# A change to a kernel

A Trainium2 kernel in Tile. Each change is traced through the code before it is run; then its result is given, and at the end why.

## The inputs

From the reference program:

~~~python
D_MODEL = 1024
BATCH = 1
SEQ = 2048
DEPTH = 2
N_A_LAYERS = DEPTH // 2
N_B_LAYERS = DEPTH - N_A_LAYERS
LRU_WIDTH = D_MODEL * 3 // 2
LRU_BLOCKS = 16
LRU_BLOCK_W = LRU_WIDTH // LRU_BLOCKS
CONV_WIDTH = 4
LRU_C = 8.0
N_Q_HEADS = 16
N_KV_HEADS = 2
GROUP = N_Q_HEADS // N_KV_HEADS
HEAD_DIM = 64
ATT_WIDTH = N_Q_HEADS * HEAD_DIM
WINDOW = 128
BLOCK = 128
EPS = 1e-6
kernel_name = "yoco_rglru_swa_sink_alibi_trunk"
_drawn_inputs = setup_inputs
def setup_inputs(seed: int = 0) -> dict:
    key = jax.random.key(seed)
    ks = jax.random.split(key, 20)
    nA, nB, R, D = N_A_LAYERS, N_B_LAYERS, LRU_WIDTH, D_MODEL
    f32 = jnp.float32
    nrm = lambda k, shape, s: jax.random.normal(k, shape, f32) * s
    x = jax.random.normal(ks[0], (BATCH, SEQ, D), f32)
    a_norm_g = 1.0 + nrm(ks[1], (nA, D), 0.02)
    a_w_in = nrm(ks[2], (nA, D, 2 * R), D ** -0.5)
    a_conv_w = nrm(ks[3], (nA, CONV_WIDTH, R), CONV_WIDTH ** -0.5)
    a_conv_b = nrm(ks[4], (nA, R), 0.01)
    a_gate_r_w = nrm(ks[5], (nA, LRU_BLOCKS, LRU_BLOCK_W, LRU_BLOCK_W), LRU_BLOCK_W ** -0.5)
    a_gate_r_b = nrm(ks[6], (nA, R), 0.01)
    a_gate_i_w = nrm(ks[7], (nA, LRU_BLOCKS, LRU_BLOCK_W, LRU_BLOCK_W), LRU_BLOCK_W ** -0.5)
    a_gate_i_b = nrm(ks[8], (nA, R), 0.01)
    a8 = jax.random.uniform(ks[9], (nA, R), f32, 0.9, 0.999)
    a0 = a8 ** (1.0 / LRU_C)
    a_lambda = jnp.log(a0) - jnp.log1p(-a0)
    a_w_out = nrm(ks[10], (nA, R, D), R ** -0.5)
    kv_norm_g = 1.0 + nrm(ks[11], (D,), 0.02)
    w_kv = nrm(ks[12], (D, 2 * N_KV_HEADS * HEAD_DIM), D ** -0.5)
    k_norm_g = 1.0 + nrm(ks[13], (HEAD_DIM,), 0.02)
    b_norm_g = 1.0 + nrm(ks[14], (nB, D), 0.02)
    b_w_in = nrm(ks[15], (nB, D, 2 * ATT_WIDTH), D ** -0.5)
    q_norm_g = 1.0 + nrm(ks[16], (nB, HEAD_DIM), 0.02)
    sinks = nrm(ks[17], (nB, N_Q_HEADS), 0.5)
    b_w_out = nrm(ks[18], (nB, ATT_WIDTH, D), ATT_WIDTH ** -0.5)
    return {"x": x, "a_norm_g": a_norm_g, "a_w_in": a_w_in, "a_conv_w": a_conv_w,
            "a_conv_b": a_conv_b, "a_gate_r_w": a_gate_r_w, "a_gate_r_b": a_gate_r_b,
            "a_gate_i_w": a_gate_i_w, "a_gate_i_b": a_gate_i_b, "a_lambda": a_lambda,
            "a_w_out": a_w_out, "kv_norm_g": kv_norm_g, "w_kv": w_kv, "k_norm_g": k_norm_g,
            "b_norm_g": b_norm_g, "b_w_in": b_w_in, "q_norm_g": q_norm_g, "sinks": sinks,
            "b_w_out": b_w_out}
def setup_inputs(seed=0):
    import zlib
    import numpy as np
    out = dict(_drawn_inputs(seed))
    spreads = {}
    factors = {'a_norm_g': 5.232,
     'a_gate_r_b': 8.0,
     'a_gate_i_b': 8.0,
     'kv_norm_g': 8.0,
     'k_norm_g': 8.0,
     'b_norm_g': 8.0,
     'q_norm_g': 8.0,
     'sinks': 64.0}
    for name, (base, spread) in spreads.items():
        noise = np.random.default_rng([zlib.crc32(name.encode()), seed]).standard_normal(out[name].shape)
        drawn = base * np.exp(spread * noise) if base else spread * noise
        out[name] = __import__('jax').numpy.asarray(drawn.astype(out[name].dtype))
    for name, factor in factors.items():
        out[name] = (out[name] * factor).astype(out[name].dtype)
    return out
~~~

## The kernel

This version passes the check below. Parts that the changes do not touch are left out, as marked.

~~~python
import itertools
import math
from contextlib import ExitStack
import numpy as np
import concourse.bass as bass
import concourse.tile as tile
from concourse import mybir
from concourse.masks import make_identity
from concourse._compat import with_exitstack
F32 = mybir.dt.float32
F16 = mybir.dt.float16
BF16 = mybir.dt.bfloat16
I32 = mybir.dt.int32
U32 = mybir.dt.uint32
AF = mybir.ActivationFunctionType
ALU = mybir.AluOpType
AX = mybir.AxisListType
P = 128
S = 2048
D = 1024
R = 1536
NB = S // P
KD = D // P
KR = R // P
CH = 512
NCH = S // CH
NTRI = 4
# ... lines 28 to 30 left out
GCOLS = 480
# ... lines 32 to 35 left out
LATER = (3, 0, 4)
RANK = (4, 5, 3, 0, 2, 4, 0, 4, 3, 1, 5, 3, 5, 0)
SLACK = 800
TURNED = ((0,), (15,), (14, 15))
LATE5 = 200
LO_POOL = (1, 2)
# ... lines 42 to 47 stand in the diff
RANKA = (2, 6, 6, 4, 5, 6, 2, 3, 4, 4, 6, 6)
FIRST_RANK = (3, 3, 2, 4, 5, 6, 5)
X_RING = (0, 1, 4)
HL_RING = (2, 3, 5)
LN2_15 = 15.0 * math.log(2.0)
ACT_, DVE_, POOL_, SP_, PE_ = range(5)
WAKE = 60
class Flag:
    def __init__(self, plan):
        self.plan, self.t, self.queue = plan, None, []
    def set(self):
        self.t = self.plan.now
        for chain, rank in self.queue:
            self.plan.step(chain, rank, self.t)
class Plan:
    def __init__(self, direct=False, weight=0, table_cost=1280):
        self.now = 0.0
        self.free = [0.0] * 5
# ... lines 66 to 73 left out
    def go(self, chain, rank):
        self.step(chain, rank, self.now + WAKE)
    def step(self, chain, rank, t, e=None):
        now, self.now = self.now, t
        r = next(chain, None)
        while r is not None and not isinstance(r, Flag) and r[0] is None:
            self.n += 1
            self.asks.append((t + r[1], rank, self.n, chain, (None, 0)))
            self.now = now
            return
        if isinstance(r, Flag):
            if r.t is None:
                r.queue.append((chain, rank))
            else:
                self.n += 1
                self.asks.append((max(t, r.t), rank, self.n, chain, (None, 0)))
        elif r is not None:
# ... lines 91 to 93 left out
            self.asks.append((t, rank, self.n, chain, r))
        self.now = now
    def begin(self, ask):
        t, rank, n, chain, r = ask
        e = r[0]
        if e is None:
            return t
        t = max(t, self.free[e])
        if len(r) > 2 and r[2]:
            t = max(t, self.port[DVE_ + POOL_ - e])
# ... lines 104 to 112 left out
    def run(self, streams, slack=0):
        heads = [next(s, None) for s in streams]
        while True:
            pe = self.free[PE_]
            best = None
            for i, h in enumerate(heads):
                if h is not None and all(f.t is not None for f in h[0]):
                    t = max([pe] + [f.t + WAKE + (0 if i else slack) for f in h[0] if f.t + WAKE > pe])
                    if best is None or t < best[0]:
                        best = (t, i)
            ask = min(self.asks, key=self.key, default=None)
            if best is None and ask is None:
                break
            if ask is None or best is not None and best[0] < self.begin(ask) + (ask[4][0] != PE_):
                t, i = best
                self.free[PE_] = t + heads[i][1]
                self.now = self.free[PE_] + (170 if heads[i][1] else 0)
                heads[i] = next(streams[i], None)
                continue
            self.asks.remove(ask)
            t, r = self.begin(ask), ask[4]
            end = t
            if r[0] is not None:
# ... lines 136 to 141 left out
                end += 170 if r[0] == PE_ else WAKE
            self.step(ask[3], ask[1], end, r[0])
        assert all(h is None for h in heads), "the plan is stuck"
@with_exitstack
def trunk(ctx, tc, x, wA, gw, par, gains, woA, wkv, wB, woB, vec, alib, out):
    nc = tc.nc
    act, dve, pool, pe = nc.scalar, nc.vector, nc.gpsimd, nc.tensor
    cp = ctx.enter_context(tc.tile_pool(name="cp", bufs=1))
    wp = ctx.enter_context(tc.tile_pool(name="wp", bufs=1))
    xk = ctx.enter_context(tc.tile_pool(name="xk", bufs=1))
    xpool = ExitStack()
    xp = xpool.enter_context(tc.tile_pool(name="xn", bufs=1))
# ... lines 154 to 160 stand in the diff
    id32 = xp.tile([P, P], F32, name="id32")
    make_identity(nc, id32)
    ones = cp.tile([P, P], F32, name="ones")
    dve.memset(ones, 1.0)
    mhalf = cp.tile([P, HEADS], F32, name="mhalf")
    dve.memset(mhalf, -0.5)
    gain = xp.tile([P, 3 * KD], F32, name="gain")
    nc.scalar.dma_start(gain, gains)
    gabs = xp.tile([P, 3 * KD], F32, name="gabs")
    dve.scalar_tensor_tensor(gabs, gain, -1.0, gain, ALU.mult, ALU.max)
    pr = xp.tile([P, KR, 8], F32, name="pr")
    yD = dr.tile([NB, P, KR, P], F32, name="yD")
    x1D = dr.tile([NB, P, D], F32, name="x1D")
    def pst(shape, dt, tag, name, bufs):
        return psum[0].tile(shape, dt, tag=tag, name=name, bufs=bufs)
    cnt = [0]
    def uniq(s):
# ... lines 178 to 184 stand in the diff
        m1 = xp.tile([n, 1], F32, tag="f2m", name=uniq("f2m"), bufs=2)
        dve.tensor_reduce(m1, tp, AX.X, ALU.max)
        m2 = xp.tile([n, 1], F32, tag="f2n", name=uniq("f2n"), bufs=2)
        dve.tensor_scalar(m2, m1, 1e-30, None, ALU.max)
        m3 = xp.tile([n, 1], F32, tag="f2o", name=uniq("f2o"), bufs=2)
        dve.tensor_scalar(m3.bitcast(U32), m2.bitcast(U32), 0x7F800000, None, ALU.bitwise_and)
        dg = xp.tile([n, n], F32, tag="f2d", name=uniq("f2d"), bufs=2)
# ... lines 192 to 198 stand in the diff
        for _ in range(t1):
            yield 1
        with tc.issue_after(lastmm[0].ins):
            tp = f2_turn(mx, n)
        yield 1
        dg = f2_round(tp, n)
        for _ in range(t2):
            yield 1
        with tc.issue_after(lastmm[0].ins):
            bp = f2_back(dg, n)
        dve.tensor_copy(keep, bp)
    lastmm = [None]
    begun = [0]
    def begin_plan():
        begun[0] = len(nc.cur_bb.bb.instructions)
    def end_plan():
        last = {}
        for ins in list(nc.cur_bb.bb.instructions)[begun[0] :]:
            if ins.engine in last:
                dep = mybir.DependencyInfo(mybir.DependencyClass.NoSync, mybir.DependencyReason.DATA)
                tc.add_manual_dep(ins, last[ins.engine], dep, reason="plan")
            last[ins.engine] = ins.name
    def col(name, n=1):
        return tmp[0].tile([P, n], F32, tag=f"{name}{n}", name=uniq(name), bufs=2)
    def mm(o, lhsT, rhs, start, stop):
        lastmm[0] = pe.matmul(o, lhsT, rhs, start=start, stop=stop, skip_group_check=True)
    cb2 = xp.tile([P, 2], F32, name="cb2")
    cneg = xp.tile([P, KR], F32, name="cneg")
    chalf = xp.tile([P, KR], F32, name="chalf")
    def wtile(name):
        return wp.tile([P, 2, 3072], F16, tag="W", name=name, bufs=4)
    def absmax_rows(src, nk, gcol, dest):
        a = col("amx", nk)
        dve.tensor_reduce(a, src, AX.X, ALU.max, apply_absolute_value=True)
        dve.tensor_tensor(a, a, gabs[:, gcol : gcol + nk], ALU.mult)
        dve.tensor_reduce(dest, a, AX.X, ALU.max)
    def row_scales(nk, gcol, inv):
        gs = col("gs", nk)
        dve.tensor_scalar(gs, gain[:, gcol : gcol + nk], inv, 16384.0, ALU.mult, ALU.mult)
        return gs
    def split_flat(src, scale, hi, lo):
        act.activation(hi, src, AF.Copy, scale=scale)
        dve.scalar_tensor_tensor(lo, src, scale, hi, ALU.mult, ALU.subtract)
    def rstd10(ss, eng):
# ... lines 243 to 246 left out
        r10 = col("r10")
        eng.tensor_scalar(r10, rs, 1024.0, None, ALU.mult)
        return r10
    def normalize(xb, hi, lo, rs=pool):
        ss = col("ss")
        act.activation(lo.bitcast(BF16), xb, AF.Square, accum_out=ss)
        split_flat(xb, rstd10(ss, rs), hi, lo)
    def flip(src, dest):
        nc.sync.dma_start_transpose(dest, src)
    def run_side(side, n, late=0):
        with tc.high_priority(offset=-late):
            for _ in range(n):
                if next(side, None) is None:
                    return
    def drain(g):
        for _ in g or ():
            pass
    PASSES = ((0, 0), (0, 1), (1, 0))
    p1pool = ExitStack()
    p1 = p1pool.enter_context(tc.tile_pool(name="p1", bufs=1, side="right"))
    ymx = xp.tile([P, NCH, KR], F32, name="ymx")
    xnT = [(xk if c > 1 else xp).tile([P, 2 * KD * CH], F16, name=f"xnT{c}") for c in range(NCH)]
    xnV = [t.rearrange("p (w k n) -> p w k n", w=2, k=KD) for t in xnT]
    uhist = xp.tile([P, KR, 3], F32, name="uhist")
    hlast = xp.tile([P, KR], F32, name="hlast")
    pwo = xp.tile([P, 1], F32, name="pwo")
    swo = xp.tile([P, 1], F32, name="swo")
    py, sy, cA = (xp.tile([P, NCH], F32, name=n) for n in ("py", "sy", "cA"))
# ... lines 275 to 281 stand in the diff
        while len(r) >= BUFS[tag] and r[-BUFS[tag]] is not f:
            f = r[-BUFS[tag]]
            yield f
        r.append(flag())
        return r[-1]
    def landing(kb):
        t = max(plan.now + 2300, plan.dma) + kb * 2.7
        plan.dma = t
        return t - plan.now
    def take_p1(tag, shape, dt=F32):
        f = yield from take(tag)
        return f, p1.tile(shape, dt, tag=tag, name=uniq(tag), bufs=BUFS[tag])
    class Fetch:
        def __init__(self, shape, src, rank):
            self.landed = flag()
            plan.go(self.steps(shape, src), rank)
        def steps(self, shape, src):
            self.free = yield from take("st")
            yield SP_, 450
            self.t = p1.tile(shape, F32, tag="st", name=uniq("st"), bufs=BUFS["st"])
            nc.sync.dma_start(self.t, src)
            yield None, landing(P * shape[-1] * (shape[1] if len(shape) > 2 else 1) / 256)
            self.landed.set()
# ... lines 305 to 308 left out
    def floor2_steps(mx, n, keep, slack=300):
        lock = yield from take("f2")
        free = yield from take("tp")
        if slack:
            yield None, slack
        yield PE_, 160
        tp = f2_turn(mx, n)
        yield DVE_, 700
        dg = f2_round(tp, n)
        free.set()
        free = yield from take("tp")
        if slack:
            yield None, slack
        yield PE_, 300
        bp = f2_back(dg, n)
        yield DVE_, 170
        dve.tensor_copy(keep, bp)
        free.set()
        lock.set()
    def max_steps(src, nk, gcol, dest):
        yield DVE_, 1750
        a = col("amx", nk)
        dve.tensor_reduce(a, src, AX.X, ALU.max, apply_absolute_value=True)
        yield DVE_, 180, 1
        dve.tensor_tensor(a, a, gabs[:, gcol : gcol + nk], ALU.mult)
        dve.tensor_reduce(dest, a, AX.X, ALU.max)
    def split_lo(src, scale, hi, lo, done, ns):
        yield DVE_, ns, 1
        dve.scalar_tensor_tensor(lo, src, scale, hi, ALU.mult, ALU.subtract)
        done.set()
    def split_steps(src, scale, hi, lo, hif, lof, ns, rank):
        yield ACT_, ns
        act.activation(hi, src, AF.Copy, scale=scale)
        hif.set()
        plan.go(split_lo(src, scale, hi, lo, lof, ns), rank)
    def split_part_steps(part, W, st, pw, rank):
        yield DVE_, 300, 1
        inv = col("inv")
        dve.reciprocal(inv, pw)
        gs = row_scales(KD, 0, inv)
        wf = yield from take("W")
        w = wtile(uniq("w")).rearrange("p a (k c) -> p a k c", k=KD)
        W["w%d" % part], W["p%d" % part], W["free%d" % part] = w, pw, wf
        hi, lo = [flag() for _ in range(KD)], [flag() for _ in range(KD)]
        W["hi%d" % part], W["lo%d" % part] = hi, lo
        W["set%d" % part].set()
        for k in range(KD):
            yield from split_steps(st[k // 4].t[:, k % 4], gs[:, k : k + 1], w[:, 0, k], w[:, 1, k], hi[k], lo[k], 580, rank)
        for h in range(2):
            yield lo[4 * h + 3]
            st[h].free.set()
    def split_gates_steps(W, load, pw, rank):
        st = load.t
        yield DVE_, 200, 1
        inv = col("inv")
        dve.reciprocal(inv, pw)
        sc = col("gsc")
        dve.tensor_scalar(sc, inv, 16384.0, None, ALU.mult)
        W["freeg"], w = yield from take_p1("gw", [P, 2, 2, GCOLS], F16)
        lo = [flag() for _ in range(2)]
        for i in range(2):
            yield from split_steps(
                st[:, i * GCOLS : (i + 1) * GCOLS], sc, w[:, 0, i], w[:, 1, i], flag(), lo[i], 690, rank
            )
        W["gt"], W["pg"] = w, pw
        yield lo[1]
# ... lines 375 to 381 stand in the diff
        dve.scalar_tensor_tensor(b2, cb2[:, 1:2], 2.0, b1, ALU.mult, ALU.add)
        pb = col("pb")
        dve.tensor_scalar(pb.bitcast(U32), b2.bitcast(U32), 0x7F800000, None, ALU.bitwise_and)
# ... lines 385 to 391 stand in the diff
        dve.tensor_scalar(cw[:, :, 0:4], pr[:, 3 * g : 3 * g + 3, 0:4], cws, None, ALU.mult)
        dve.tensor_scalar(cw[:, :, 4:5], pr[:, 3 * g : 3 * g + 3, 4:5], cbs, None, ALU.mult)
        isig = col("isig")
        dve.tensor_scalar(isig, pb, 2.0**-14, None, ALU.mult)
        W["cw"], W["isig"], W["pb"] = cw, isig, pb
        W["x"].set()
    def scales_g(W):
        rsc = col("rsc")
        dve.tensor_scalar(rsc, W["pb"], W["pg"], 2.0**-28, ALU.mult, ALU.mult)
        gsc = col("gsc2")
        dve.tensor_scalar(gsc, W["p1"], 2.0**-24, None, ALU.mult)
        W["rsc"], W["gsc"] = rsc, gsc
        W["g"].set()
    def weights():
        W = {k: flag() for k in ("set0", "set1", "gates", "x", "g")}
        return W
    WS = [weights() for _ in range(NTRI)]
    unit_f = [flag() for _ in range(NTRI * NCH)]
    def wsrc(g, part, h):
        c0 = part * R + g * 384
        return wA[:, c0 : c0 + 384].rearrange("(k p) c -> p k c", p=P)[:, 4 * h : 4 * h + 4]
    def part_max_steps(st, m):
        mx = col("mx", 2)
        for h in range(2):
            yield st[h].landed
            yield from max_steps(st[h].t, 4, 4 * h, mx[:, h : h + 1])
        yield DVE_, 160
        dve.tensor_reduce(m, mx, AX.X, ALU.max)
    def gates_max_steps(load, m):
        yield load.landed
        yield DVE_, 1150
        dve.tensor_reduce(m, load.t, AX.X, ALU.max, apply_absolute_value=True)
    def prep(g):
        W = WS[g]
        rank = RANKA[9]
        yield unit_f[4 * (g - 1) + PREP_AT[g - 1]]
        st = [Fetch([P, 4, 384], wsrc(g, 0, h), rank) for h in range(2)]
        sg = Fetch([P, 2 * GCOLS], gw[g], rank)
        m = col("m", 2)
        yield from part_max_steps(st, m[:, 0:1])
# ... lines 432 to 437 stand in the diff
        scales_x(g, W)
        yield from split_gates_steps(W, sg, pw[:, 1:2], rank)
        m = col("m")
        yield from part_max_steps(st, m)
        pw = col("pw1")
        yield from floor2_steps(m, 1, pw)
        yield from split_part_steps(1, W, st, pw, rank)
        yield DVE_, 180, 1
        scales_g(W)
    def mm_slot():
        r = rings.setdefault("mm", [])
        f = None
        while len(r) >= BUFS["mm"] and r[-BUFS["mm"]] is not f:
            f = r[-BUFS["mm"]]
            yield [f], 0
        r.append(flag())
        return r[-1]
    def proj(W, part, j, c, name):
        free = yield from mm_slot()
        o = pst([P, CH], F32, "mm", uniq(name), BUFS["mm"])
        w = W["w%d" % part]
        n = 0
        for wi, xi in PASSES:
            f = W["lo%d" % part] if wi else W["hi%d" % part]
            for k0 in range(0, KD, 4):
                yield f[k0 : k0 + 4], 864
                for k in range(k0, k0 + 4):
                    mm(o, w[:, wi, k, j * P : (j + 1) * P], xnV[c][:, xi, k, :], n == 0, n == 3 * KD - 1)
                    n += 1
        return o, free
    def proj_first(W):
        fr = []
        for _ in range(3):
            f = yield from mm_slot()
# ... lines 472 to 492 stand in the diff
            g, c = divmod(u, NCH)
            W = WS[g]
            un = units[u]
            yield [W["set0"]] + xn_f[c], 0
            unit_f[u].set()
            if u == 0:
                o, fr = yield from proj_first(W)
                for j in range(3):
                    plan.go(inx(un, j, o[j], fr[j]), RANKA[0])
# ... lines 502 to 507 left out
            if c == NCH - 1:
                W["free0"].set()
# ... lines 510 to 518 left out
    class Unit:
        def __init__(self, u):
            self.u, (self.g, self.c) = u, divmod(u, NCH)
            self.W = WS[self.g]
            self.b3 = None
            self.xs, self.hls, self.gss, self.qs, self.pg, self.pr = ({} for _ in range(6))
            self.ri, self.rif = [{}, {}], [{}, {}]
            self.xf, self.hf, self.gf, self.qf = ({} for _ in range(4))
            self.conv, self.silu, self.i, self.pg_f, self.pr_f = ([flag() for _ in range(3)] for _ in range(5))
    units = [Unit(u) for u in range(NTRI * NCH)]
    hist_f = [[flag() for _ in range(NCH)] for _ in range(KR)]
    last_f = [[flag() for _ in range(NCH)] for _ in range(KR)]
    y_f = [[flag() for _ in range(NCH)] for _ in range(KR)]
    yD_f = [[flag() for _ in range(NCH)] for _ in range(KR)]
    def history(t, c, u, done):
        yield POOL_, 110, 1
# ... lines 535 to 537 left out
    def inx(un, j, o, free):
        g, c, W = un.g, un.c, un.W
# ... lines 540 to 543 left out
        yield ACT_, 580
        act.copy(u[:, 3:], o)
        hd = flag()
        yield POOL_, 110, 1
# ... lines 548 to 556 left out
        un.xf[j], xc = yield from take_p1("xc", [P, CH])
        cw = W["cw"]
        yield ACT_, 785
        act.activation(xc, o, AF.Identity, bias=cw[:, j, 4:5], scale=cw[:, j, 3:4])
        free.set()
        for d in range(3):
            yield DVE_, 690, 1
            dve.scalar_tensor_tensor(xc, u[:, d : d + CH], cw[:, j, d : d + 1], xc, ALU.mult, ALU.add)
        plan.go(together([hd], uf), 0)
        un.xs[j] = xc
        un.hf[j], hl = yield from take_p1("hl", [P, 2, CH], F16)
        yield ACT_, 620
        act.copy(hl[:, 0], xc)
        if j in LO_POOL:
            yield POOL_, 1100, 1
        else:
            yield DVE_, 690, 1
        (pool if j in LO_POOL else dve).tensor_tensor(hl[:, 1], xc, hl[:, 0], ALU.subtract)
        un.hls[j] = hl
        if un.b3 is None:
            un.b3 = 0
            un.b3f, un.b3 = yield from take_p1("b3", [P, 2, CH], F16)
        while not hasattr(un, "b3f"):
            yield None, 100
        yield SP_, 100
        r = slice(32 * j, 32 * j + 32)
        nc.sync.dma_start(un.b3[r], hl[r])
        yield None, 2100
        un.conv[j].set()
    def gates(un):
        W = un.W
        yield un.conv + [W["gates"], W["g"]], 0
        gt, hls, b3 = W["gt"], un.hls, un.b3
        for w in range(2):
            fr, o = [], []
            for j in range(3):
                f = yield from mm_slot()
                fr.append(f)
                o.append(pst([P, CH], F32, "mm", uniq("pr"), BUFS["mm"]))
# ... lines 596 to 607 stand in the diff
        un.b3f.set()
        if un.c == NCH - 1:
            W["freeg"].set()
    def tables(un):
        W, t0 = un.W, 3 * un.g
        for j in range(3):
# ... lines 614 to 616 left out
            un.gf[j], gs = yield from take_p1("gs", [P, CH])
            yield ACT_, 690, 0, "silu"
            act.activation(gs, o, AF.Silu, scale=W["gsc"])
            free.set()
            un.gss[j] = gs
            un.silu[j].set()
        for w in range(2):
            yield un.pr_f[w]
            o, fr = un.pr[w]
            for j in range(3):
                un.rif[w][j], v = yield from take_p1(f"ri{w}", [P, CH])
                yield ACT_, 780, 0, "sig"
                act.activation(v, o[j], AF.Sigmoid, bias=pr[:, t0 + j, 5 + w : 6 + w], scale=W["rsc"])
                fr[j].set()
# ... lines 631 to 633 left out
        for j in range(3):
            un.qf[j], q = yield from take_p1("q", [P, CH])
            yield ACT_, 725, 0, "sig"
            act.activation(q, ra[j], AF.Tanh, scale=chalf[:, t0 + j : t0 + j + 1])
            un.qs[j] = q
            plan.go(inputs(un, j), RANKA[4])
        for j in range(3):
            yield ACT_, 720, 0, "exp"
            act.activation(ra[j], ra[j], AF.Exp, scale=cneg[:, t0 + j : t0 + j + 1])
        for j in range(3):
            yield ACT_, 630, 0, "sqrt"
# ... lines 645 to 647 left out
        for un in units:
            yield from tables(un)
    def inputs(un, j):
        i = un.ri[1][j]
        yield DVE_, 700, 1
        dve.scalar_tensor_tensor(i, un.xs[j], un.W["isig"], i, ALU.mult, ALU.mult)
        un.xf[j].set()
        un.i[j].set()
    def keep_last(t, c, h, done):
        yield POOL_, 110, 1
# ... lines 658 to 660 left out
    def recur(un, j):
# ... lines 662 to 684 left out
        gs = un.gss[j]
        yield DVE_, 690, 1
        dve.tensor_tensor(gs, h, gs, ALU.mult)
        plan.go(together([hd], hf), 0)
        plan.go(store(un, j, t, gs), RANKA[8])
        yield DVE_, 690
        dve.tensor_reduce(ymx[:, c, t : t + 1], gs, AX.X, ALU.max, apply_absolute_value=True)
        y_f[t][c].set()
    def store(un, j, t, gs):
        c = un.c
        yield POOL_, 640
        pool.dma_start(
            yD[4 * c : 4 * c + 4, :, t, :].rearrange("b p n -> p b n"),
            gs.rearrange("p (b n) -> p b n", n=P),
# ... lines 699 to 703 left out
    xsf = [next(take("W"), None) for _ in range(2)]
    xs_free = rings["W"]
    xs2 = [wtile(f"xs{i}").rearrange("p a c -> p (a c)").bitcast(F32) for i in range(2)]
# ... lines 707 to 709 left out
        landed, free = flag(), flag()
    x_hi, x_lo = ([flag() for _ in range(CH // P)] for _ in range(2))
    xn_f = [[]] + [[flag() for _ in range(CH // P)] for _ in range(NCH - 1)]
    x0_f = [flag() for _ in range(CH // P)]
    xload = [flag() for _ in range(NB - 4)]
    xfree = [flag() for _ in range(NB - 4)]
# ... lines 716 to 721 stand in the diff
        yield None, landing(kb)
# ... lines 723 to 731 stand in the diff
        yield SP_, 600
        nc.sync.dma_start(st3.t, wsrc(0, 1, 0))
        plan.go(arrive(768, st3.landed), 0)
        plan.go(first_others([st3, Fetch([P, 4, 384], wsrc(0, 1, 1), 0)]), FIRST_RANK[1])
    def first_norm(b):
        xb = xb0[b]
        yield x0_f[b]
        f0, hi = yield from take_p1("ri0", [P, D], F16)
        f1, lo = yield from take_p1("ri1", [P, D], F16)
        r10 = yield from norm_steps(xb, lo)
# ... lines 742 to 765 stand in the diff
        yield ACT_, 1250
        ss = xp.tile([P, 1], F32, tag="nss", name=uniq("ss"), bufs=4)
        act.activation(lo.bitcast(BF16), xb, AF.Square, accum_out=ss)
        yield POOL_, 190, 1
        var = xp.tile([P, 1], F32, tag="nvar", name=uniq("var"), bufs=4)
        pool.tensor_scalar(var, ss, 1.0 / D, EPS, ALU.mult, ALU.add)
        yield POOL_, 575
        rs = xp.tile([P, 1], F32, tag="nrs", name=uniq("rs"), bufs=4)
        pool.tensor_tensor(rs, var, mhalf[:, 0:1], ALU.pow)
        yield POOL_, 220, 1
# ... lines 776 to 786 stand in the diff
        yield DVE_, 500, 1
        cabs = xp.tile([P, KR, 5], F32, name="cabs")
        dve.scalar_tensor_tensor(cabs, pr[:, :, 0:5], -1.0, pr[:, :, 0:5], ALU.mult, ALU.max)
        csum = xp.tile([P, KR], F32, name="csum")
        dve.tensor_reduce(csum, cabs[:, :, 0:4], AX.X, ALU.add)
        cmx = xp.tile([P, 2], F32, name="cmx")
# ... lines 793 to 799 stand in the diff
        W = WS[0]
        sg = Fetch([P, 2 * GCOLS], gw[0], FIRST_RANK[1])
        m = col("m", 2)
        yield from part_max_steps(st, m[:, 0:1])
        yield from gates_max_steps(sg, m[:, 1:2])
        pw = col("pw1", 2)
        yield from floor2_steps(m, 2, pw)
        plan.go(first_gates(sg, pw), FIRST_RANK[3])
        yield from split_part_steps(1, W, st, pw[:, 0:1], FIRST_RANK[1])
    def first_gates(sg, pw):
        W = WS[0]
        yield from split_gates_steps(W, sg, pw[:, 1:2], FIRST_RANK[3])
# ... lines 812 to 815 left out
    def decay():
# ... lines 817 to 819 left out
        lamv = pr[:, :, 7]
# ... lines 821 to 823 left out
        yield ACT_, 220, 0, "exp"
# ... lines 825 to 830 left out
        dve.reciprocal(e3, e2)
# ... lines 832 to 849 left out
    def ring_loads():
        for p in range(NB - 4):
# ... lines 852 to 857 left out
            yield SP_, 450
            load_x(1 + p // 4, p % 4, xb0[X_RING[p % 3]])
            plan.go(arrive(512, xload[p]), 0)
    def norm_chain():
        for p in range(NB - 4):
# ... lines 863 to 870 left out
            xb, t = xb0[X_RING[p % 3]], xb0[HL_RING[p % 3]].bitcast(F16)
            hi, lo = t[:, 0:D], t[:, D : 2 * D]
            r10 = yield from norm_steps(xb, lo)
            yield ACT_, 1150
            act.activation(hi, xb, AF.Copy, scale=r10)
            yield DVE_, 1285, 1
            dve.scalar_tensor_tensor(lo, xb, r10, hi, ALU.mult, ALU.subtract)
            xfree[p].set()
            plan.go(norm_flip(p, c, b, t), RANKA[7])
    def norm_flip(p, c, b, t):
        yield SP_, 2000
        flip(t, xnV[c].rearrange("p w k n -> p (w k) n")[:, :, b * P : (b + 1) * P])
# ... lines 883 to 897 left out
    def w_out():
# ... lines 899 to 916 left out
        for k, ld in enumerate(wo_loads(rank)):
            if k % 3 == 0:
                yield from take("W")
                wo.append(wtile(uniq("wo")).rearrange("p a (k c) -> p a k c", k=3))
            yield ld.landed
            w, lo = wo[-1], wo_f[k]
            yield from split_steps(ld.t, swo, w[:, 0, k % 3], w[:, 1, k % 3], flag(), lo, WO_NS, RANKA[10])
            plan.go(together([lo], ld.free), 0)
    def y_scales_steps():
# ... lines 926 to 930 left out
        dve.tensor_reduce(ym, ymx[:, 0:2], AX.X, ALU.max)
        yield from floor2_steps(ym, 2, py[:, 0:2])
# ... lines 933 to 935 left out
        dve.reciprocal(iy, py[:, 0:2])
# ... lines 937 to 946 left out
    def out_loads(b):
        yb, xb, yh = out_views(b)
        nc.sync.dma_start(yb, yD[b].rearrange("p t n -> p (t n)"))
        nc.sync.dma_start(xb, x[b * P : (b + 1) * P, :])
    def out_parts(b):
# ... lines 952 to 956 left out
        yield SP_, 900
        out_loads(b)
        yield None, 5500
        yb, xb, yh = out_views(b)
        sc = sy[:, b // 4 : b // 4 + 1]
        yield ACT_, 1580
        act.activation(yh[0], yb, AF.Copy, scale=sc)
        yield DVE_, 1820, 1
        dve.scalar_tensor_tensor(yh[1], yb, sc, yh[0], ALU.mult, ALU.subtract)
        yparts_f[b].set()
    def out_products(b):
        yb, xb, yh = out_views(b)
        o, fr = [], []
        for lo, hi in ((0, 9), (9, KR)):
            for n in range(2):
                if lo == 0:
                    f = yield from mm_slot()
                    fr.append(f)
                    o.append(pst([P, CH], F32, "mm", uniq("po"), BUFS["mm"]))
                for t in range(lo, hi):
                    yield [yparts_f[b], wo_f[t]], 648
                    for yi, wi in PASSES:
                        mm(
                            o[n],
                            yh[yi][:, t * P : (t + 1) * P],
                            wo[t // 3][:, wi, t % 3, n * CH : (n + 1) * CH],
                            t == 0 and yi == 0 and wi == 0,
                            t == KR - 1 and wi == 1,
                        )
        left = [2]
        for n in range(2):
            plan.go(out_add(b, n, o[n], fr[n], xb, left), RANKA[11])
    def out_add(b, n, o, free, xb, left):
        xs_ = xb[:, n * CH : (n + 1) * CH]
        yield DVE_, 750, 1
        dve.scalar_tensor_tensor(xs_, o, cA[:, b // 4 : b // 4 + 1], xs_, ALU.mult, ALU.add)
        free.set()
        left[0] -= 1
        if left[0] == 0:
            yield POOL_, 640
            pool.dma_start(x1D[b], xb)
# ... lines 998 to 1004 stand in the diff
    plan.go(first_scales(), FIRST_RANK[5])
    plan.go(decay(), FIRST_RANK[6])
    plan.go(ring_loads(), RANKA[7])
    plan.go(norm_chain(), RANKA[7])
    for g in range(1, NTRI):
# ... lines 1010 to 1017 left out
    wq = [bw.tile([P, 2, 2, 2 * D], F16, name=f"wq{i}") for i in range(4)]
    wk = bw.tile([P, 2, KD, 256], F16, name="wk")
    vecs = bw.tile([P, 144], F32, name="vecs")
    xT = [bw.tile([P, 2 * KD, P], F16, name=f"xT{i}") for i in range(2)]
    nc.sync.dma_start(vecs, vec)
    pBs = bw.tile([P, 4], F32, name="pBs")
    pB = {k: pBs[:, i : i + 1] for i, k in enumerate(("kv", "q", "g", "o"))}
    swb = bw.tile([P, 1], F32, name="swb")
    def out_block(b):
        c = b // 4
# ... lines 1028 to 1034 stand in the diff
                for t in range(lo, hi):
                    for yi, wi in PASSES:
                        mm(
                            o[n],
                            yh[yi][:, t * P : (t + 1) * P],
                            wo[t // 3][:, wi, t % 3, n * CH : (n + 1) * CH],
                            t == 0 and yi == 0 and wi == 0,
                            t == KR - 1 and wi == 1,
                        )
                yield 1
        for n in range(2):
            xs_ = xb[:, n * CH : (n + 1) * CH]
            dve.scalar_tensor_tensor(xs_, o[n], cA[:, c : c + 1], xs_, ALU.mult, ALU.add)
        pool.dma_start(x1D[b], xb)
    def ahead(loads, n):
        q, loads = [], list(loads)
        for _ in range(len(loads)):
            while len(q) <= n and loads:
                q.append(loads.pop(0)())
# ... lines 1054 to 1060 left out
        st = bstage().rearrange("p (k c) -> p k c", k=4)
# ... lines 1062 to 1064 left out
        st = bstage()
# ... lines 1066 to 1070 left out
    def prep_B():
# ... lines 1072 to 1074 left out
        for i, st in enumerate(ahead(kv_loads + wB_loads + woB_loads, 3)):
# ... lines 1076 to 1080 left out
            else:
                k, h = ((i - 2) // 2, i % 2) if i < 2 + 2 * KD else (i - 2 - 2 * KD, 2)
                dve.tensor_reduce(mq[:, h, k : k + 1], st, AX.X, ALU.max, apply_absolute_value=True)
            yield 1
        tiles = ahead(kv_loads + wB_loads, 3)
        st = next(tiles)
        dve.tensor_reduce(m4[:, 0:1], mx, AX.X, ALU.max)
        for h in range(2):
            dve.tensor_tensor(mq[:, h], mq[:, h], gabs[:, 2 * KD : 3 * KD], ALU.mult)
        dve.tensor_reduce(m4[:, 1:4], mq, AX.X, ALU.max)
        yield from floor2_apart(m4, 4, pBs, 2, 4)
        inv = col("inv", 4)
        dve.reciprocal(inv, pBs)
        dve.tensor_scalar(swb, inv[:, 3:4], 16384.0, None, ALU.mult)
        gsk = row_scales(KD, KD, inv[:, 0:1])
        gsb = [xp.tile([P, KD], F32, name=f"gsb{h}") for h in range(2)]
        for h in range(2):
            dve.tensor_scalar(gsb[h], gain[:, 2 * KD :], inv[:, h + 1 : h + 2], 16384.0, ALU.mult, ALU.mult)
        for i in range(2 + 2 * KD):
            if i:
                st = next(tiles)
# ... lines 1102 to 1112 left out
    def orow(wi, k):
        i = 2 * (k % 4) + wi
        return xnT[2 + k // 4][:, i * D : (i + 1) * D]
    def ws_load(k):
        st = ws.tile([P, D], F32, tag="ws", name=uniq("ws"), bufs=2)
# ... lines 1118 to 1120 left out
        for k, st in enumerate(ahead([lambda k=k: ws_load(k) for k in range(KD)], 1)):
# ... lines 1122 to 1135 left out
        for _ in out_block(b):
# ... lines 1137 to 1148 left out
    p3 = ctx.enter_context(tc.tile_pool(name="p3", bufs=1, reuse_waits="tile"))
    tmp[0] = p3
# ... lines 1151 to 1164 left out
    dve.tensor_reduce(ggm, gg, AX.X, ALU.max, apply_absolute_value=True)
# ... lines 1166 to 1184 left out
    pool.affine_select(negt, ones, [[1, P]], ALU.is_gt, 0.0, base=0, channel_multiplier=-1)
# ... lines 1186 to 1202 left out
    st = [dict() for _ in range(NB)]
    bsf = lambda n: slice(8 * n, 8 * n + 8)
    flag = lambda: Flag(plan)
    plan = Plan()
# ... lines 1207 to 1215 left out
    def proj3(o, xt, w, n0, n1, nk=KD):
        d = 4 * (n1 - n0) / 2.4
        i = 0
        for xi, wi in PASSES:
# ... lines 1220 to 1227 left out
        free = taken("mm")
# ... lines 1229 to 1234 left out
    def project(b):
        xt = xT[b % 2]
# ... lines 1237 to 1243 left out
    def project_gate(b):
        xt = xT[b % 2]
# ... lines 1246 to 1287 left out
        left, free = [4], None
# ... lines 1289 to 1366 left out
        for _, f in due:
# ... lines 1368 to 1374 left out
    def turn(src, dest, n, engine, done):
        free = None
# ... lines 1377 to 1379 left out
        free = taken("s")
        tp = pst([P, KD, P], F16, "s", uniq("tp"), 3)
# ... lines 1382 to 1393 left out
    def fetch_chain(b):
# ... lines 1395 to 1397 left out
        xb = p3.tile([P, D], F32, tag="x1", name=uniq("x1"), bufs=4)
# ... lines 1399 to 1402 left out
    def norm_chain():
        for b in range(1, NB):
            yield F["x1"][b]
            xb = st[b]["x1"]
            hi, lo = xhl[:, 0:D], xhl[:, D : 2 * D]
# ... lines 1408 to 1417 left out
            r10 = col("r10")
# ... lines 1419 to 1573 left out
    def softmax(b, n):
# ... lines 1575 to 1582 left out
        for h in range(8 * n, 8 * n + 8):
            yield ACT_, 480, 0, "exp"
            act.activation(
# ... lines 1586 to 1589 left out
                scale=ssc[:, h : h + 1],
# ... lines 1591 to 1651 left out
    def gate_chain(b, i):
# ... lines 1653 to 1655 left out
        y, gs = yS, d["gs"]
# ... lines 1657 to 1663 left out
        dve.tensor_reduce(ya, yi, AX.X, ALU.max, apply_absolute_value=True)
# ... lines 1665 to 1734 left out
def _layout(inputs):
    f = lambda n: np.ascontiguousarray(np.asarray(inputs[n]), dtype=np.float32)
    wr, wi = f("a_gate_r_w")[0], f("a_gate_i_w")[0]
    gw = np.zeros((NTRI, P, 2, GCOLS), np.float32)
# ... lines 1739 to 1780 left out
def kernel(**inputs):
# ... lines 1782 to 1785 left out
    for name, a in _layout(inputs).items():
        a = np.ascontiguousarray(a)
        arrays[f"in_{name}_dram"] = a
        args.append(
            nc.dram_tensor(f"in_{name}_dram", a.shape, mybir.dt.from_np(a.dtype), kind="ExternalInput").ap()
        )
    for i, (shape, dtype) in enumerate(_OUTS):
        dt = mybir.dt.from_np(np.dtype(dtype))
        args.append(nc.dram_tensor(f"out_{i}_dram", shape, dt, kind="ExternalOutput").ap())
# ... lines 1795 to 1798 left out
~~~

## The check

Each version is built for the chip and then run in the instruction-level simulator with its race detector on. The run must end, and the outputs must be finite and agree with the reference within bounds. A version can fail by a data race, a semaphore race, a deadlock, NaN or inf, wrong values, a read of memory that it has not written, or a refusal by the build. The simulator fills memory that was never written with NaN and refuses most reads of bytes that still belong to an earlier tile. Tile gives a tile its slot at its first write; tiles of one tag take their slots in the order in which the code first writes them, while other ready work may be reordered; a deadlock over slots is found when the kernel is built.

## Change 1, to the kernel above

~~~diff
--- before.py
+++ after.py
@@ -42,6 +42,8 @@
 PREP_AT = (2, 1, 0, 3)
 FIRST = ((0, 1), (1, 2), (2, 4))
 OUT_PLANNED = 2
+MM_A, TP_A = 7, 1
+BY_PE, BY_POOL = (0, 1), (0,)
 WEIGHT = 30
 TABLE = 0
 WO_NS = 1200
@@ -154,7 +156,6 @@
     tmp = [xp]
     dr = ctx.enter_context(tc.tile_pool(name="dr", bufs=1, space=bass.MemoryType.DRAM))
     psA = ExitStack()
-    tpb = [2]
     psum = [psA.enter_context(tc.tile_pool(name="psA", bufs=1, space=bass.MemoryType.PSUM))]
     id16 = cp.tile([P, P], F16, name="id16")
     make_identity(nc, id16)
@@ -178,7 +179,7 @@
         cnt[0] += 1
         return f"{s}_{cnt[0]}"
     def f2_turn(mx, n):
-        tp = pst([n, P], F32, "tp", uniq("f2t"), 2)
+        tp = pst([n, P], F32, "tp", uniq("f2t"), TP_A)
         pe.transpose(tp, mx, id32)
         return tp
     def f2_round(tp, n):
@@ -192,7 +193,7 @@
         dve.tensor_scalar(dg, id32[:n, :n], m3, None, ALU.mult)
         return dg
     def f2_back(dg, n):
-        bp = pst([P, n], F32, "tp", uniq("f2b"), 2)
+        bp = pst([P, n], F32, "tp", uniq("f2b"), TP_A)
         pe.matmul(bp, ones[:n, :], dg, start=True, stop=True)
         return bp
     def floor2_apart(mx, n, keep, t1, t2):
@@ -275,7 +276,7 @@
     plan = Plan(True, WEIGHT, TABLE)
     flag = lambda: Flag(plan)
     rings = {}
-    BUFS = dict(W=4, st=3, mm=6, tp=2, u=3, xc=4, hl=4, b3=2, gs=4, ri0=4, ri1=4, q=3, h=2, gw=2, f2=1)
+    BUFS = dict(W=4, st=3, mm=MM_A, tp=TP_A, u=3, xc=4, hl=4, b3=2, gs=4, ri0=4, ri1=4, q=3, h=2, gw=2, f2=1)
     def take(tag):
         r = rings.setdefault(tag, [])
         f = None
@@ -375,7 +376,7 @@
         load.free.set()
         W["gates"].set()
     def scales_x(g, W):
-        px = W["p0"]
+        px = W["px"]
         b1 = col("b1")
         dve.tensor_scalar(b1, px, cb2[:, 0:1], 4096.0, ALU.mult, ALU.mult)
         b2 = col("b2")
@@ -385,7 +386,7 @@
         ipb = col("ipb")
         dve.reciprocal(ipb, pb)
         cws = col("cws")
-        dve.tensor_scalar(cws, ipb, px, 1.0 / 1024.0, ALU.mult, ALU.mult)
+        dve.tensor_scalar(cws, ipb, W["p0"], 1.0 / 1024.0, ALU.mult, ALU.mult)
         cbs = col("cbs")
         dve.tensor_scalar(cbs, ipb, 16384.0, None, ALU.mult)
         cw = xp.tile([P, 3, 5], F32, tag="cwS", name=uniq("cwS"), bufs=2)
@@ -432,6 +433,7 @@
         yield from gates_max_steps(sg, m[:, 1:2])
         pw = col("pw0", 2)
         yield from floor2_steps(m, 2, pw)
+        W["px"] = pw[:, 0:1]
         yield from split_part_steps(0, W, st, pw[:, 0:1], rank)
         st = [Fetch([P, 4, 384], wsrc(g, 1, h), rank) for h in range(2)]
         yield DVE_, 900, 1
@@ -472,21 +474,27 @@
             fr.append(f)
         o = [pst([P, CH], F32, "mm", uniq("pu"), BUFS["mm"]) for _ in range(3)]
         w = W["w0"]
-        for i, (b0, b1) in enumerate(FIRST):
+        todo = [[b, n, 0] for b in FIRST for n in range(len(PASSES))]
+        begun = False
+        while todo:
+            for it in todo:
+                (b0, b1), n, k = it
+                wi, xi = PASSES[n]
+                need = [(x_lo if xi else x_hi)[b] for b in range(b0, b1)] + [W["lo0" if wi else "hi0"][k]]
+                if all(f.t is not None and f.t <= plan.now - 100 for f in need):
+                    break
+            else:
+                yield [], 40
+                continue
             cs = slice(b0 * P, b1 * P)
-            d = max(65, (b1 - b0) * P / 2.4)
-            for n, (wi, xi) in enumerate(PASSES):
-                for k in range(KD):
-                    need = [(x_lo if xi else x_hi)[b] for b in range(b0, b1)] + [W["lo0" if wi else "hi0"][k]]
-                    yield need, 3 * d
-                    for j in range(3):
-                        mm(
-                            o[j][:, cs],
-                            w[:, wi, k, j * P : (j + 1) * P],
-                            xnV[0][:, xi, k, cs],
-                            i == 0 and n == 0 and k == 0,
-                            n == 2 and k == KD - 1,
-                        )
+            yield [], 3 * max(62, (b1 - b0) * P / 2.4)
+            it[2] += 1
+            if it[2] == KD:
+                todo.remove(it)
+            last = not any(t[0] == (b0, b1) for t in todo)
+            for j in range(3):
+                mm(o[j][:, cs], w[:, wi, k, j * P : (j + 1) * P], xnV[0][:, xi, k, cs], not begun, last)
+            begun = True
         return o, fr
     def products():
         for u in range(NTRI * NCH):
@@ -596,12 +604,14 @@
                 yield [], 648
                 for n, (wi, xi) in enumerate(PASSES):
                     mm(o[j], gt[:, wi, w, j * P : (j + 1) * P], hls[j][:, xi], n == 0, False)
-            yield [], 670
+            un.pr[w] = o, fr
+        for w in range(2):
+            yield [], (740, 670)[w]
             for n, (wi, xi) in enumerate(PASSES):
                 for j in range(3):
                     r = slice(32 * j, 32 * j + 32)
-                    mm(o[j][r], gt[0:96, wi, w, 384 + 32 * j : 416 + 32 * j], b3[0:96, xi], False, n == 2)
-            un.pr[w] = o, fr
+                    o = un.pr[w][0][j]
+                    mm(o[r], gt[0:96, wi, w, 384 + 32 * j : 416 + 32 * j], b3[0:96, xi], False, n == 2)
             un.pr_f[w].set()
         for j in range(3):
             un.hf[j].set()
@@ -716,6 +726,7 @@
     hlfree = [flag() for _ in range(NB - 4)]
     x0free = [flag() for _ in range(CH // P)]
     par_f, decay_f = flag(), flag()
+    w0_f, w0_st, w0_lo, px_f = [flag() for _ in range(4)], [], [flag() for _ in range(KD)], flag()
     def load_x(c, b, dst):
         nc.sync.dma_start(dst, x[c * CH + b * P : c * CH + (b + 1) * P, :])
     def arrive(kb, f):
@@ -723,9 +734,18 @@
         f.set()
     def first_loads():
         for b in range(CH // P):
-            yield SP_, 450
+            yield SP_, 500
             load_x(0, b, xb0[b])
             plan.go(arrive(512, x0_f[b]), 0)
+            if b == 0:
+                for h in range(2):
+                    t = p1.tile([P, 4, 384], F32, tag="st", name=uniq("st"), bufs=BUFS["st"])
+                    for i in range(2):
+                        yield SP_, 500
+                        nc.sync.dma_start(t[:, 2 * i : 2 * i + 2], wsrc(0, 0, h)[:, 2 * i : 2 * i + 2])
+                        plan.go(arrive(384, w0_f[2 * h + i]), 0)
+                    next(take("st"), None)
+                    w0_st.append(t)
         yield SP_, 450
         nc.sync.dma_start(pr, par.rearrange("p (t c) -> p t c", c=8))
         plan.go(arrive(48, par_f), 0)
@@ -742,24 +762,32 @@
         yield ACT_, 1150
         act.activation(hi, xb, AF.Copy, scale=r10)
         plan.go(first_turn(b, 0, hi, f0), FIRST_RANK[2])
-        yield DVE_, 1285, 1
-        dve.scalar_tensor_tensor(lo, xb, r10, hi, ALU.mult, ALU.subtract)
+        if b in BY_POOL:
+            yield POOL_, 2200, 1
+        else:
+            yield DVE_, 1285, 1
+        (pool if b in BY_POOL else dve).scalar_tensor_tensor(lo, xb, r10, hi, ALU.mult, ALU.subtract)
         x0free[b].set()
         plan.go(first_turn(b, 1, lo, f1), FIRST_RANK[2])
     def first_turn(b, w, src, fl):
-        free = yield from take("tp")
-        tp = pst([P, KD, P], F16, "tp", uniq("xt"), BUFS["tp"])
-        yield PE_, 620
-        for k in range(KD):
-            pe.transpose(tp[:, k], src[:, k * P : (k + 1) * P], id16)
         dest = xnV[0][:, w, :, b * P : (b + 1) * P]
-        if w == 0:
-            yield ACT_, 1000
-            act.copy(dest, tp)
+        if b not in BY_PE:
+            yield SP_, 1900
+            flip(src, dest)
+            yield None, 2500
         else:
-            yield DVE_, 690
-            dve.tensor_copy(dest, tp)
-        free.set()
+            free = yield from take("mm")
+            tp = pst([P, KD, P], F16, "mm", uniq("xt"), BUFS["mm"])
+            yield PE_, 620
+            for k in range(KD):
+                pe.transpose(tp[:, k], src[:, k * P : (k + 1) * P], id16)
+            if w == 0:
+                yield ACT_, 1000
+                act.copy(dest, tp)
+            else:
+                yield DVE_, 690
+                dve.tensor_copy(dest, tp)
+            free.set()
         fl.set()
         (x_lo if w else x_hi)[b].set()
     def norm_steps(xb, lo):
@@ -776,11 +804,53 @@
         r10 = xp.tile([P, 1], F32, tag="nr10", name=uniq("r10"), bufs=4)
         pool.tensor_scalar(r10, rs, 1024.0, None, ALU.mult)
         return r10
-    def first_weights(st):
-        m0, pw0 = col("m"), col("pw0")
-        yield from part_max_steps(st, m0)
-        yield from floor2_steps(m0, 1, pw0, 0)
-        yield from split_part_steps(0, WS[0], st, pw0, FIRST_RANK[0])
+    def first_weights():
+        W = WS[0]
+        a = col("amx", KD)
+        for q in range(4):
+            yield w0_f[q]
+            yield DVE_, 930
+            dve.tensor_reduce(
+                a[:, 2 * q : 2 * q + 2], w0_st[q // 2][:, 2 * (q % 2) : 2 * (q % 2) + 2], AX.X, ALU.max, apply_absolute_value=True
+            )
+        yield DVE_, 360, 1
+        dve.tensor_tensor(a, a, gabs[:, 0:KD], ALU.mult)
+        m0 = col("m0")
+        dve.tensor_reduce(m0, a, AX.X, ALU.max)
+        free = yield from take("tp")
+        yield PE_, 300
+        tot = pst([P, 1], F32, "tp", uniq("tot"), TP_A)
+        pe.matmul(tot, ones, m0, start=True, stop=True)
+        yield DVE_, 800, 1
+        t = col("tot")
+        dve.tensor_scalar(t, tot, 1e-30, None, ALU.max)
+        free.set()
+        p0 = col("pw0f")
+        dve.tensor_scalar(p0.bitcast(U32), t.bitcast(U32), 0x7F800000, None, ALU.bitwise_and)
+        inv = col("inv")
+        dve.reciprocal(inv, p0)
+        gs = row_scales(KD, 0, inv)
+        next(take("W"), None)
+        wf = rings["W"][-1]
+        w = wtile(uniq("w")).rearrange("p a (k c) -> p a k c", k=KD)
+        W["w0"], W["p0"], W["free0"] = w, p0, wf
+        hi = [flag() for _ in range(KD)]
+        W["hi0"], W["lo0"] = hi, w0_lo
+        W["set0"].set()
+        for k in range(KD):
+            yield DVE_, 320, 1
+            dve.tensor_scalar(w[:, 0, k], w0_st[k // 4][:, k % 4], gs[:, k : k + 1], None, ALU.mult)
+            hi[k].set()
+        for k in range(KD):
+            plan.go(first_lo(w0_st[k // 4][:, k % 4], gs[:, k : k + 1], w[:, 0, k], w[:, 1, k], k), FIRST_RANK[0])
+        px = col("pw0")
+        W["px"] = px
+        yield from floor2_steps(m0, 1, px)
+        px_f.set()
+    def first_lo(src, scale, hi, lo, k):
+        yield from split_lo(src, scale, hi, lo, w0_lo[k], 580)
+        if k % 4 == 3:
+            rings["st"][k // 4].set()
     def first_scales():
         W = WS[0]
         yield par_f
@@ -793,7 +863,7 @@
         dve.tensor_reduce(cmx[:, 0:1], csum, AX.X, ALU.max)
         dve.tensor_reduce(cmx[:, 1:2], cabs[:, :, 4], AX.X, ALU.max)
         yield from floor2_steps(cmx, 2, cb2)
-        yield W["set0"]
+        yield px_f
         yield DVE_, 900, 1
         scales_x(0, W)
     def first_others(st):
@@ -998,7 +1068,7 @@
             yield None, 2500
             out_f[b].set()
     begin_plan()
-    plan.go(first_weights([Fetch([P, 4, 384], wsrc(0, 0, h), 0) for h in range(2)]), FIRST_RANK[0])
+    plan.go(first_weights(), FIRST_RANK[0])
     plan.go(first_loads(), 1)
     for b in range(CH // P):
         plan.go(first_norm(b), FIRST_RANK[4])
@@ -1028,7 +1098,7 @@
         yb, xb, yh = out_views(b)
         out_loads(b)
         split_flat(yb, sy[:, c : c + 1], *yh)
-        o = [pst([P, CH], F32, "mm", uniq("po"), 6) for _ in range(2)]
+        o = [pst([P, CH], F32, "mm", uniq("po"), MM_A) for _ in range(2)]
         for lo, hi in ((0, 9), (9, KR)):
             for n in range(2):
                 i = 0
~~~

### Trace

1. The diff in order.
   - Constants `MM_A, TP_A = 7, 1`, `BY_PE`, `BY_POOL`; `tpb` is removed.
   - `f2_turn`/`f2_back`: tag "tp" goes from 2 buffers to 1.
   - `BUFS`: mm 7, tp 1.
   - `scales_x`: reads `W["px"]` for the bound and `W["p0"]` for `cws`.
   - `prep`: sets `W["px"]`.
   - `proj_first`: a polled `todo` list picks the matmul order.
   - `gates`: the 32-row products move after both gates' main products.
   - New flags `w0_f`, `w0_lo`, `px_f` and list `w0_st`.
   - `first_loads`: weights enter "st" tiles in quarters.
   - `first_norm`: block 0's low half goes to Pool.
   - `first_turn`: blocks 2 and 3 use a DMA transpose, blocks 0 and 1 use tag "mm".
   - `first_weights` is rewritten and `first_lo` is new.
   - `first_scales` waits on `px_f`; `out_block` uses `MM_A`.

2. PSUM space. An mm tile is `[P, CH]` F32, 512*4 = 2048 bytes. The transposed tile is `[P, KD, P]` F16, 8*128*2 = 2048 bytes, one bank also. Seven plus one is eight banks, the whole of PSUM as the Trainium skill's PSUM page gives it (8 banks of 2 KiB). It fits exactly.

3. One "tp" buffer: does anything hold one while asking for a second? `floor2_steps` takes, calls `f2_turn`, reads through `f2_round`, does `free.set()`, and only then takes again. `floor2_apart` has the same order: `f2_round(tp, n)` consumes `tp` before `f2_back`. `first_weights` takes one for `tot`, reads it in `dve.tensor_scalar(t, tot, ...)`, frees it, and calls `floor2_steps` afterwards. There is no nested hold. Any other use of "tp" or `tpb` stands in lines left out.

4. The mm ring at the start. `proj_first` takes 3 slots; `first_turn` takes blocks 0 and 1, high and low, so 4. That totals 7, and the eighth taker waits for `r[-7]`. The turns do not depend on `proj_first` finishing, while `proj_first` depends on the turns; all seven fit together, so no cycle arises there.

5. `proj_first` indices. `todo` has 3 blocks * 3 passes = 9 entries with k from 0. First trip: k = 0 is unpacked, `it[2]` becomes 1, and the three matmuls carry `start = not begun` = True, one per bank, since `begun = True` follows the j loop. The next block's columns have clear bits and overwrite, as the PSUM page states for flags 0 after a clearing matmul. A second pass on the same columns accumulates.
   Last trip of a block: `it[2] == KD` removes the entry and `last` is true only if no other pass of that block remains. Every (block, pass, k) is issued once; 9*8 = 72 trips of three.

6. Can the polled loop issue a matmul before its operand is written in program order? The test is `f.t is not None and f.t <= plan.now - 100`. `hi[k].set()` follows the `tensor_scalar`; `split_lo` sets its flag after the instruction; `x_hi[b].set()` comes after the copy or flip. The writer is therefore always emitted first and Tile orders the rest. `W["hi0"]` and `W["lo0"]` are assigned before `W["set0"].set()`, which `products` awaits.
   Can `yield [], 40` spin for ever? Each turn advances `free[PE_]` by 40. Other asks win once their start is no later, and a PE ask at an equal start wins through the strict `<`. Progress continues.

7. Does the weight load match its readers? `wsrc(0,0,h)[:, 2*i:2*i+2]` fills k rows 4h+2i and 4h+2i+1, raising `w0_f[2h+i]`. For q = 3 the reader uses `w0_st[1][:, 2:4]` into `a[:, 6:8]`, which matches. `w0_st.append(t)` happens after both issues but arrival is at least 2300 later, so index 1 exists. `next(take("st"), None)` appends immediately, since at most two of three entries exist. So `rings["st"][0]` and `[1]` are those tiles' flags. `first_lo` sets them at k = 3 and 7; the eight chains share rank, cost and start, and are queued in k order. The tie rule is in left-out lines, but equal keys fall to the earliest list entry under `min`.

8. The W ring. `xsf` put two entries in, so `next(take("W"), None)` appends the third and `rings["W"][-1]` is it. Group 0's second weight needs step 7's later loads, so it cannot be ahead.

9. Values. `tot` is the sum over partitions of row maxima, broadcast by `ones`; it is at least the maximum, so fp16 cannot overflow. It can be up to 128 times larger, so scaled weights shrink by up to 2^7 from 16384: typical values stay in the tens and the low parts near 0.01, which fp16 holds to about 6e-8. Accuracy is kept.
   The scale actually used is `p0`; `cws` undoes it with `W["p0"]`, while the bound uses `px`. For g >= 1, `split_part_steps` sets `p0` to the same `pw[:, 0:1]` as `px`. `first_scales` waits for `px_f`, set after `p0` and `px` are both written. Column tags "m01", "tot1", "pw0f1" and "pw01" do not collide with "m1" or "pw02".

10. Pool's new operation: `scalar_tensor_tensor` on `lo`, `xb`, `hi`, all SBUF, so the PSUM ban does not apply. The Trainium skill does not list that operation for Pool; nothing printed forbids it. The DMA transposes for blocks 2 and 3 are 2-byte, SBUF-bound and on the sync queue, like `norm_flip`. All printed transposes share that queue, which meets the DMA page's one-stream warning.

11. Gates. `un.pr[w] = o, fr` is set for both w before the second loop; `o = un.pr[w][0][j]` then addresses the right bank, with start False after the full 128-row start. `pr_f[w].set()` still follows the stop matmul.
    Does holding six tiles block? Gate 0's banks now stay held until gate 1's three are taken: 6 of 7. The silu tiles are consumed first in `tables`; if three were still pending they are freed by ACT without waiting for gates. A block would need two foreign tiles held by a chain that waits on this unit's sigmoids, such as the next unit's `inx` stalled on "xc". Whether those are issued before `gates` is in the left-out part of `products`. The printed lines do not show it.

12. Weighing. No certain fault follows. The riskiest new accesses are the polled matmuls in `proj_first`, closed by the `f.t is not None` test, and the six-bank hold in `gates`, covered by `MM_A` = 7 as far as printed. The remaining doubt is a stuck plan at build time; a pass is expected.

Verdict before the run: it passes the check (chance of passing: 77 in 100).

### Result

The version was refused by the build.

~~~text
ValueError: I-153: Engine Pool is invalid for TensorScalarPtr instruction. Must be DVE. A scalar_tensor_tensor runs only on the Vector engine (DVE), and the compiler refuses the program. Use nc.vector.scalar_tensor_tensor
  line 1084, in trunk: plan.run([products()])
  line 145, in run: self.step(ask[3], ask[1], end, r[0])
  line 80, in step: r = next(chain, None)
  line 769, in first_norm: (pool if b in BY_POOL else dve).scalar_tensor_tensor(lo, xb, r10, hi, ALU.mult, ALU.subtract)
~~~

## Why change 1 failed

Another version passed the same check. Against the failing version:

~~~diff
--- before.py
+++ after.py
@@ -43,7 +43,7 @@
 FIRST = ((0, 1), (1, 2), (2, 4))
 OUT_PLANNED = 2
 MM_A, TP_A = 7, 1
-BY_PE, BY_POOL = (0, 1), (0,)
+BY_PE, BY_POOL = (0, 1), ()
 WEIGHT = 30
 TABLE = 0
 WO_NS = 1200
@@ -219,8 +219,8 @@
                 dep = mybir.DependencyInfo(mybir.DependencyClass.NoSync, mybir.DependencyReason.DATA)
                 tc.add_manual_dep(ins, last[ins.engine], dep, reason="plan")
             last[ins.engine] = ins.name
-    def col(name, n=1):
-        return tmp[0].tile([P, n], F32, tag=f"{name}{n}", name=uniq(name), bufs=2)
+    def col(name, n=1, bufs=2):
+        return tmp[0].tile([P, n], F32, tag=f"{name}{n}", name=uniq(name), bufs=bufs)
     def mm(o, lhsT, rhs, start, stop):
         lastmm[0] = pe.matmul(o, lhsT, rhs, start=start, stop=stop, skip_group_check=True)
     cb2 = xp.tile([P, 2], F32, name="cb2")
@@ -389,17 +389,17 @@
         dve.tensor_scalar(cws, ipb, W["p0"], 1.0 / 1024.0, ALU.mult, ALU.mult)
         cbs = col("cbs")
         dve.tensor_scalar(cbs, ipb, 16384.0, None, ALU.mult)
-        cw = xp.tile([P, 3, 5], F32, tag="cwS", name=uniq("cwS"), bufs=2)
+        cw = xp.tile([P, 3, 5], F32, tag="cwS", name=uniq("cwS"), bufs=3)
         dve.tensor_scalar(cw[:, :, 0:4], pr[:, 3 * g : 3 * g + 3, 0:4], cws, None, ALU.mult)
         dve.tensor_scalar(cw[:, :, 4:5], pr[:, 3 * g : 3 * g + 3, 4:5], cbs, None, ALU.mult)
-        isig = col("isig")
+        isig = col("isig", bufs=3)
         dve.tensor_scalar(isig, pb, 2.0**-14, None, ALU.mult)
         W["cw"], W["isig"], W["pb"] = cw, isig, pb
         W["x"].set()
     def scales_g(W):
-        rsc = col("rsc")
+        rsc = col("rsc", bufs=3)
         dve.tensor_scalar(rsc, W["pb"], W["pg"], 2.0**-28, ALU.mult, ALU.mult)
-        gsc = col("gsc2")
+        gsc = col("gsc2", bufs=3)
         dve.tensor_scalar(gsc, W["p1"], 2.0**-24, None, ALU.mult)
         W["rsc"], W["gsc"] = rsc, gsc
         W["g"].set()
~~~

The rule comes from the message: "A scalar_tensor_tensor runs only on the Vector engine (DVE)". Change 1 sets `BY_POOL = (0,)` and, in `first_norm`, writes `(pool if b in BY_POOL else dve).scalar_tensor_tensor(lo, xb, r10, hi, ALU.mult, ALU.subtract)`. For `b = 0` the expression selects `pool`, which is `nc.gpsimd`. While the plan runs from `plan.run([products()])`, that chain is stepped past `yield POOL_, 2200, 1`, and the call is refused as "Engine Pool is invalid for TensorScalarPtr instruction". The builder stops at this call, so nothing later is judged.

In the kernel before the change the same operation was `dve.scalar_tensor_tensor(lo, xb, r10, hi, ...)` for every block; the fixed engine protected it.

The repair's `BY_POOL = ()` makes the condition false for all four blocks, so the call goes to `dve` again. That is a cure: the illegal instruction is no longer emitted. The remaining hunks of the repair raise buffer counts and have no part in this refusal.

On a chip. The build refuses this version, so no program exists and nothing reaches a chip.

The trace in hindsight. Step 10 went wrong. It reached the exact line, noted that "The Trainium skill does not list that operation for Pool", and closed with "nothing printed forbids it". The absence of a ban was taken as leave. The printed code gave a warning: the visible Pool compute calls are `tensor_scalar`, `tensor_tensor` and `affine_select`, while every other visible `scalar_tensor_tensor` is on `dve`, even where `LO_POOL` moves a low half: there `(pool if j in LO_POOL else dve)` issues a `tensor_tensor`. None of this proves the ban, but it left legality unsettled, and step 12 did not carry that doubt: it named only a stuck plan.

Step 9 has a smaller slip. A sum at least the maximum does rule out overflow, and "typical values stay in the tens" is plausible though stated without a computation, but the figure for the low parts is wrong: near 0.01 neighbouring fp16 values lie 2^-17, about 7.6e-6, apart, and 6e-8 is the spacing only among the smallest fp16 values. The rounding error is then below 4e-6 beside values in the tens, so the conclusion on accuracy stands.

Step 6 misreads the tie rule in one clause, "Other asks win once their start is no later": by `best[0] < self.begin(ask) + (ask[4][0] != PE_)` an ask that is not for `PE_` wins only when it starts at least 1 earlier. Since each idle turn moves `free[PE_]` on by 40, such an ask still gets its turn, so the conclusion stands.

To carry over. When an edit moves an existing instruction to another engine, check that this very operation is legal there; for `scalar_tensor_tensor` the builder accepts the Vector engine only, even with all operands in SBUF.
